# A change to a kernel

A Trainium2 kernel in Tile. Each change is traced through the code before it is run; then its result is given, and at the end why.

## The inputs

From the reference program:

~~~python
D_MODEL = 1024
BATCH = 1
SEQ = 512
DEPTH = 2
GRID_W = 64
CTX_LEN = 256
N_MIXERS = 3
N_HEADS = 16
N_KV_HEADS = 4
HEAD_DIM = 64
Q_PER_KV = N_HEADS // N_KV_HEADS
WINDOW = 128
ATTN_BLOCK = 128
ATTN_SCALE = HEAD_DIM ** -0.5
ROPE_BASE = 10000.0
ROPE_FREQS = HEAD_DIM // 4
CHUNK = 128
GMLP_WIDTH = D_MODEL
GMLP_GROUPS = 8
GMLP_GROUP_DIM = GMLP_WIDTH // GMLP_GROUPS
CONV_WIDTH = 3
N_EXPERTS = 16
N_EXPERT_GROUPS = 4
EXPERTS_PER_GROUP = N_EXPERTS // N_EXPERT_GROUPS
TOP_K = 2
D_EXPERT = 512
MOE_BLOCK = 128
ALPHA = (2 * DEPTH) ** 0.25
BETA = (8 * DEPTH) ** -0.25
LN_EPS = 1e-5
kernel_name = "hybrid_dit_interleaved_moe"
_drawn_inputs = setup_inputs
def setup_inputs(seed: int = 0) -> dict:
    key = jax.random.key(seed)
    keys = jax.random.split(key, 32)
    kgen = (keys[i] for i in range(32))
    D = D_MODEL
    def nrm(shape, scale):
        return jax.random.normal(next(kgen), shape, jnp.float32) * scale
    n_a = len(range(0, DEPTH, N_MIXERS))
    n_b = len(range(1, DEPTH, N_MIXERS))
    n_c = len(range(2, DEPTH, N_MIXERS))
    qkv_width = (N_HEADS + 2 * N_KV_HEADS) * HEAD_DIM
    return {
        "x": nrm((BATCH, SEQ, D), 1.0),
        "c": nrm((BATCH, D), 1.0),
        "ctx": nrm((BATCH, CTX_LEN, D), 1.0),
        "c_ctx": nrm((D,), 1.0),
        "w_mod": nrm((DEPTH, D, 6 * D), 0.5 * D ** -0.5),
        "b_mod": nrm((DEPTH, 6 * D), 0.02),
        "ln1_g": 1.0 + nrm((DEPTH, D), 0.02),
        "ln1_b": nrm((DEPTH, D), 0.02),
        "ln2_g": 1.0 + nrm((DEPTH, D), 0.02),
        "ln2_b": nrm((DEPTH, D), 0.02),
        "router_w": nrm((D, N_EXPERTS), D ** -0.5),
        "router_bias": nrm((N_EXPERTS,), 0.01),
        "moe_w1": nrm((DEPTH, N_EXPERTS, D, D_EXPERT), D ** -0.5),
        "moe_w3": nrm((DEPTH, N_EXPERTS, D, D_EXPERT), D ** -0.5),
        "moe_w2": nrm((DEPTH, N_EXPERTS, D_EXPERT, D), BETA * D_EXPERT ** -0.5),
        "a_w_qkv": nrm((n_a, D, qkv_width), D ** -0.5),
        "a_w_o": nrm((n_a, N_HEADS * HEAD_DIM, D), BETA * (N_HEADS * HEAD_DIM) ** -0.5),
        "a_sink": nrm((n_a, N_HEADS), 0.5),
        "b_w_in": nrm((n_b, D, 2 * GMLP_WIDTH), D ** -0.5),
        "b_b_in": nrm((n_b, 2 * GMLP_WIDTH), 0.02),
        "b_ln_g": 1.0 + nrm((n_b, GMLP_WIDTH), 0.02),
        "b_ln_b": nrm((n_b, GMLP_WIDTH), 0.02),
        "b_w_s": nrm((n_b, GMLP_GROUPS, CHUNK, CHUNK), 0.5 * CHUNK ** -0.5),
        "b_b_s": 1.0 + nrm((n_b, CHUNK, GMLP_GROUPS), 0.02),
        "b_w_out": nrm((n_b, GMLP_WIDTH, D), BETA * GMLP_WIDTH ** -0.5),
        "c_w_in": nrm((n_c, D, 3 * D), D ** -0.5),
        "c_w_conv": nrm((n_c, CONV_WIDTH, D), CONV_WIDTH ** -0.5),
        "c_w_out": nrm((n_c, D, D), BETA * D ** -0.5),
    }
def setup_inputs(seed=0):
    import zlib
    import numpy as np
    out = dict(_drawn_inputs(seed))
    spreads = {}
    factors = {'ctx': 5.907,
     'b_mod': 3.123,
     'a_sink': 64.0,
     'b_b_in': 8.0,
     'b_ln_g': 64.0,
     'b_ln_b': 64.0,
     'b_b_s': 38.935,
     'router_bias': 2.708}
    for name, (base, spread) in spreads.items():
        noise = np.random.default_rng([zlib.crc32(name.encode()), seed]).standard_normal(out[name].shape)
        drawn = base * np.exp(spread * noise) if base else spread * noise
        out[name] = jnp.asarray(drawn.astype(out[name].dtype))
    for name, factor in factors.items():
        out[name] = (out[name] * factor).astype(out[name].dtype)
    return out
~~~

## The kernel

This version passes the check below. Parts that the changes do not touch are left out, as marked.

~~~python
import math
from contextlib import ExitStack
import concourse.bass as bass
import concourse.tile as tile
from concourse import mybir
from concourse._compat import with_exitstack
F32 = mybir.dt.float32
F32R = mybir.dt.float32r
BF = mybir.dt.bfloat16
I32 = mybir.dt.int32
AF = mybir.ActivationFunctionType
OP = mybir.AluOpType
AX = mybir.AxisListType
ALPHA = 4.0 ** 0.25
EPS = 1e-5
D = 1024
T = 512
NT = 4
E = 16
NB, NX = 23, 14
NEG = -1.0e30
OOB = 16384.0
MD = 2
MLS, MLR = 6, 12
NS, NP, NU = 28, 12, 8
C_ID, C_COS, C_SIN, C_T16, C_PAIR, C_MISC, C_IOTA, C_KEEP = 0, 128, 384, 640, 896, 912, 944, 1072
C_MP, C_MN, C_TRI, C_SEL, C_SELX, C_END = 1072, 1200, 1328, 1456, 1584, 1712
def make_consts():
    import numpy as np
    a = np.zeros((128, C_END), np.float32)
    i = np.arange(128)
# ... lines 32 to 40 left out
    sgn = np.tile(np.concatenate([-np.ones(16), np.ones(16)]), 2)[None, :]
    a[:, C_COS:C_COS + 256] = cos.reshape(4, 128, 64).transpose(1, 0, 2).reshape(128, 256)
    a[:, C_SIN:C_SIN + 256] = (sin * sgn).reshape(4, 128, 64).transpose(1, 0, 2).reshape(128, 256)
    a[:, C_IOTA:C_IOTA + 128] = i[None, :]
    a[:, C_TRI:C_TRI + 128] = (i[:, None] < i[None, :])
    a[:, C_SEL:C_SEL + 128] = (i % 32 == 0)[:, None]
# ... lines 47 to 57 left out
def hybrid_kernel(ctx: ExitStack, tc: tile.TileContext, A, out, dbg=None, stop=None):
    nc = tc.nc
    dbg = dbg or {}
    V, SC, PE, GP, SP = nc.vector, nc.scalar, nc.tensor, nc.gpsimd, nc.sync
    cst = ctx.enter_context(tc.tile_pool(name="cst", bufs=1))
    S = ctx.enter_context(tc.tile_pool(name="s", bufs=NS))
    XP = ctx.enter_context(tc.tile_pool(name="xp", bufs=6))
    sm = ctx.enter_context(tc.tile_pool(name="sm", bufs=1))
    ps = ctx.enter_context(tc.tile_pool(name="ps", bufs=2, space=bass.MemoryType.PSUM))
    dr = ctx.enter_context(tc.tile_pool(name="dr", bufs=1, space=bass.MemoryType.DRAM))
    pass
    uid = [0]
    def nid():
        uid[0] += 1
        return uid[0]
    def slot(shape, dt=F32, nm="s"):
        return S.tile(shape, dt, name=f"{nm}{nid()}", tag="s")
    def xslot(shape, dt=F32, nm="x"):
        return XP.tile(shape, dt, name=f"{nm}{nid()}", tag="x")
    def pslot():
        return PP[0].tile([128, 640], F32, name=f"P{nid()}", tag="P")
    def hslot(shape, dt=F32, nm="h"):
        return PP[0].tile(shape, dt, name=f"{nm}{nid()}", tag="h")
    def uslot(shape, dt=F32, nm="u"):
        return PP[0].tile(shape, dt, name=f"{nm}{nid()}", tag="u")
    def psA():
        return ps.tile([128, 1024], F32, name=f"pa{nid()}", tag="A", bufs=2)
    def psB():
        return ps.tile([128, 512], F32, name=f"pb{nid()}", tag="B", bufs=2)
    def psT(dt=F32):
        return ps.tile([128, 512], dt, name=f"pt{nid()}", tag="T", bufs=2)
    def small(shape, dt=F32, nm="m", bufs=2):
        return sm.tile(shape, dt, name=f"{nm}_{nid()}", tag=nm, bufs=bufs)
    def tt2(shape, dt=F32, nm="t"):
        return sm.tile(shape, dt, name=f"{nm}_{nid()}", tag="t2", bufs=9)
# ... lines 93 to 103 left out
    def moe_pieces(l):
        r = []
        for i in range(E):
            if i >= NX:
                r += [("moe", l, i - 1, j) for j in range(8, 12)]
            r += [("moe", l, i, j) for j in range(8)]
            if 0 < i < NX:
                r += [("moe", l, i - 1, j) for j in range(8, 12)]
        return r + [("moe", l, E - 1, j) for j in range(8, 12)]
# ... lines 113 to 117 left out
    KSPLIT = ("qkv", "wo", "moe", "winv", "winu", "wout")
    raws, pairs, wdma = {}, {}, [None]
    issued, nsplit = [0], [0]
    LS, LR = [4], [8]
# ... lines 122 to 147 left out
    def col(i):
        return i - 2 if i < E - 1 else NB - 2
    def fetch(l, c, j):
        R = RT[l]
# ... lines 152 to 163 left out
    def split(src):
        hi = slot([128, 1024], F32R, "wh")
        lo = slot([128, 1024], F32R, "wl")
        SC.copy(hi, src)
        V.tensor_sub(lo, src, hi.bitcast(F32))
        return hi, lo
# ... lines 170 to 184 left out
    def raw(*p):
        i = pos[p]
        used.add(i)
        issue(i + 1)
        return raws[p]
    def hl(*p):
        ensure_split(pos[p] + 1)
        return pairs[p]
    def adv(*p):
        i = pos[p]
        issue(i + 1 + LR[0])
        ensure_split(i + 1 + LS[0])
        issue(i + 1 + LS[0] + LR[0])
    zero = cst.tile([128, 128], F32, name="zero")
    GP.memset(zero, 0.0)
    cc = cst.tile([128, C_KEEP], F32, name="cc")
# ... lines 201 to 203 left out
    cvec = cst.tile([128, 16], F32, name="cvec")
    SC.dma_start(cvec, A["cvec"])
    bcol = cst.tile([128, 2, 48], F32, name="bcol")
    SC.dma_start(bcol, A["bcol"])
    sinkv = cst.tile([128, 16], F32, name="sinkv")
    SC.dma_start(sinkv, A["sink"].to_broadcast([128, 16]))
    rb = cst.tile([128, 16], F32, name="rb")
    SC.dma_start(rb, A["rbias"].to_broadcast([128, 16]))
    rw = cst.tile([128, 8, 16], F32, name="rw")
    SC.dma_start(rw, A["rw"])
    binu = cst.tile([128, 8], F32, name="binu")
    SC.dma_start(binu, A["binu"])
    binv, g2, b2 = [], [], []
    gcol = cst.tile([128, 16], F32, name="gcol")
    SC.dma_start(gcol, A["gcol"])
    lncol = cst.tile([128, 2, 4, 8], F32, name="lncol")
    SC.dma_start(lncol, A["lncol"])
    onesf = cst.tile([128, 128], F32, name="onesf")
    GP.memset(onesf, 1.0)
    idf = cc[:, C_ID:C_ID + 128]
    cs = cst.tile([128, 8, 32], F32, name="cs")
    SC.activation(cs[:, :, 0:16], cvec[:, 0:8, None].to_broadcast([128, 8, 16]), AF.Silu)
    SC.activation(cs[:, :, 16:32], cvec[:, 8:16, None].to_broadcast([128, 8, 16]), AF.Silu)
    sel2 = cst.tile([128, 2], F32R, name="sel2")
    V.tensor_copy(sel2[:, 0:1], ct[:, C_SEL - C_KEEP:C_SEL - C_KEEP + 1])
    V.tensor_copy(sel2[:, 1:2], ct[:, C_SELX - C_KEEP:C_SELX - C_KEEP + 1])
    idr = cst.tile([128, 128], F32R, name="idr")
    V.tensor_copy(idr, idf)
    idb = cst.tile([128, 128], BF, name="idb")
    V.tensor_copy(idb, idf)
    mk = cst.tile([128, 2, 128], BF, name="mk")
    V.tensor_copy(mk.rearrange("p a b -> p (a b)"), ct[:, C_MP - C_KEEP:C_MP - C_KEEP + 256])
    iotab = cst.tile([128, 128], BF, name="iotab")
    V.tensor_copy(iotab, cc[:, C_IOTA:C_IOTA + 128])
    trib = cst.tile([128, 128], BF, name="trib")
    V.tensor_copy(trib, ct[:, C_TRI - C_KEEP:C_TRI - C_KEEP + 128])
    onesb = cst.tile([128, 128], BF, name="onesb")
    V.memset(onesb, 1.0)
    selr = cst.tile([128, 128], F32R, name="selr")
    V.tensor_copy(selr, ct[:, C_SEL - C_KEEP:C_SEL - C_KEEP + 128])
    nsink = cst.tile([128, 16], F32, name="nsink")
    V.tensor_scalar(nsink, sinkv, -1.0, None, op0=OP.mult)
    aux = cst.tile([128, 4, 4], BF, name="aux")
# ... lines 247 to 250 left out
    mdr = dr.tile([8, D], F32, name="mdr")
    hdr = dr.tile([T, D], F32, name="hdr")
    ydr = dr.tile([NB * 128, D], F32, name="ydr")
    mcol = cst.tile([128, 16, 2], F32, name="mcol")
    mv = [cst.tile([128, 48], F32, name=f"mv{l}") for l in range(2)]
# ... lines 256 to 305 left out
    def load_row(ap, nm="row", alloc=slot):
        t = alloc([128, D], F32, nm)
        SC.dma_start(t, ap.to_broadcast([128, D]))
        return t
# ... lines 310 to 315 left out
    def hsplit(src, hi, lo, k, col, n):
        g, b = mcol[:, 8 + k, col:col + 1], mcol[:, k, col:col + 1]
        tmp = tt2([128, 512], F32, "ht")[:, :n]
        V.tensor_scalar(tmp, src, g, b, op0=OP.mult, op1=OP.add)
        SC.activation(hi, src, AF.Identity, bias=b, scale=g)
        V.tensor_sub(lo, tmp, hi.bitcast(F32))
    cT, hT = {}, {}
    att = ExitStack()
    PP = [att.enter_context(tc.tile_pool(name="ph", bufs=8))]
# ... lines 325 to 340 left out
    def proj(p, h, i, w, c):
        r = slice(i * 128, (i + 1) * 128)
        for j in range(4):
            wh, wl = hl(w, 4 * c + j)
            for kk in range(2):
                k = 2 * j + kk
                hh, hlo = h[k]
                o = slice(kk * 512, kk * 512 + 512)
                PE.matmul(p, hh[:, r], wh[:, o], start=(k == 0), stop=False)
                PE.matmul(p, hh[:, r], wl[:, o], start=False, stop=False)
                PE.matmul(p, hlo[:, r], wh[:, o], start=False, stop=(k == 7))
# ... lines 352 to 372 left out
    def flush():
        while todo:
            todo.pop(0)()
# ... lines 376 to 389 left out
        V.tensor_tensor(kl, kv_, kh.bitcast(F32), op=OP.subtract)
        def tail():
            for s, src in ((0, kh), (1, kl)):
                pt = psT(F32R)
                for g in range(4):
                    PE.transpose(pt[:, g * 128:(g + 1) * 128], src[:, g].rearrange("p a d -> p (a d)"), idr)
                pv = pt.bitcast(F32).rearrange("p (g n) -> p g n", g=4)
                cp = SC.copy if s == 0 else V.tensor_copy
                if i < 4:
                    for b in range(2):
                        cp(kT[s][b][:, :, i * 128:(i + 1) * 128], pv[:, 2 * b:2 * b + 2])
                else:
                    cp(kTc[s][:, :, (i - 4) * 128:(i - 3) * 128], pv)
# ... lines 403 to 407 left out
    def gem(n):
        for _ in range(n):
            if nmod[0] < 96:
                gemt(nmod[0] // 48, nmod[0] % 48)
                nmod[0] += 1
# ... lines 413 to 424 left out
        def tail():
            for s in range(2):
                pt = psT(F32R)
                for h in range(4):
                    PE.transpose(pt[:, h * 128:(h + 1) * 128], qbs[s][:, h].rearrange("p a d -> p (a d)"), idr)
                (SC.copy if s == 0 else V.tensor_copy)(qT[c, t][:, s * 4:s * 4 + 4, :],
                                                       pt.bitcast(F32).rearrange("p (g n) -> p g n", g=4))
# ... lines 432 to 440 left out
    OT = {}
    LR[0] = 6
    def att_unit(t, p, prev):
# ... lines 444 to 447 left out
        P = {}
# ... lines 449 to 477 left out
    def att_pv(t, p, P, kbs, es):
# ... lines 479 to 485 left out
        for i, kb in enumerate(kbs):
            tl = slot([128, 2, 512], F32, "PT")
            for a in range(2):
# ... lines 489 to 492 left out
                if a == 0:
                    yield
            def mm(i=i, kb=kb, tl=tl):
                for a in range(2):
                    g = 2 * p + a
                    PE.matmul(po[a * 64:(a + 1) * 64, :], Vt[kb // 3][:, kb % 3, g * 64:(g + 1) * 64], tl[:, a, :],
                              start=(i == 0), stop=(i == nb - 1), skip_group_check=True)
# ... lines 500 to 505 left out
        for a in range(2):
            PE.matmul(pr[a * 64:(a + 1) * 64, :], onesf[:, 0:64], dg[a].rearrange("p h n -> p (h n)"),
                      start=True, stop=True, skip_group_check=True)
        rs = tt2([128, 512], F32, "rs_")
        SC.copy(rs, pr)
        OT[t, p] = slot([128, 2, 512], F32R, "OT")
        V.tensor_mul(rs, po, rs)
        SC.copy(OT[t, p][:, 0, :], rs)
        V.tensor_sub(OT[t, p][:, 1, :], rs, OT[t, p][:, 0, :].bitcast(F32))
    att.close()
    PP[0] = att.enter_context(tc.tile_pool(name="pp", bufs=NP))
# ... lines 517 to 522 left out
    for _ in att_pv(*prev):
        pass
    gem(96)
    [dump(f"OT{t}{p}", OT[t, p].bitcast(F32).rearrange("p b c -> p (b c)")) for t in range(4) for p in range(2)]
    if stop == "attn": return
    att.close()
    PP[0] = ctx.enter_context(tc.tile_pool(name="pu", bufs=NU))
    def ln_stats(z, w):
        st = small([128, 2, 6], F32, w + "st")
        for i in range(2):
            V.bn_stats(st[:, i, :], z[:, i * 512:(i + 1) * 512])
        return ln_rstd(st, w)
    def ln_rstd(st, w):
        mv = small([128, 2], F32, w + "mv")
        V.bn_aggr(mv, st)
        v = small([128, 3], F32, w + "nv")
        V.tensor_scalar(v[:, 0:1], mv[:, 1:2], EPS, None, op0=OP.add)
        y = small([128, 1], F32, w + "ny")
        yi = y.bitcast(I32)
        V.tensor_scalar(yi, v[:, 0:1].bitcast(I32), 1, None, op0=OP.arith_shift_right)
        V.tensor_scalar(yi, yi, -1, 0x5F3759DF, op0=OP.mult, op1=OP.add)
        V.tensor_scalar(v[:, 1:2], v[:, 0:1], 0.25, None, op0=OP.mult)
        V.tensor_scalar(v[:, 2:3], v[:, 0:1], 0.0625, None, op0=OP.mult)
        u = small([128, 1], F32, w + "nu")
        for i in range(3):
            V.scalar_tensor_tensor(u, y, v[:, i:i + 1], y, op0=OP.mult, op1=OP.mult)
            V.scalar_tensor_tensor(y, u, -3.0, y, op0=OP.add, op1=OP.mult)
        V.tensor_scalar(y, y, -0.125, None, op0=OP.mult)
        nmr = small([128, 1], F32, w + "nm")
        V.scalar_tensor_tensor(nmr, mv[:, 0:1], -1.0, y, op0=OP.mult, op1=OP.mult)
        return y, nmr
    RT = {}
    def ln1_rows(l):
        ga = load_row(mdr[l * 4:l * 4 + 1, :], alloc=uslot)
        G = load_row(mdr[l * 4 + 2:l * 4 + 3, :], alloc=uslot)
        B = load_row(mdr[l * 4 + 1:l * 4 + 2, :], alloc=uslot)
        g1 = load_row(A["ln1_g"][l:l + 1, :], alloc=uslot)
        b1 = load_row(A["ln1_b"][l:l + 1, :], alloc=uslot)
        t = uslot([128, D], F32, "row")
        GP.tensor_mul(t, G, b1)
        GP.tensor_add(B, B, t)
        V.tensor_mul(G, G, g1)
        SC.mul(g1, g1, ALPHA)
        SC.mul(b1, b1, ALPHA)
        gc = small([128, 8], F32, "gc")
        bc = small([128, 8], F32, "bc")
        V.tensor_mul(gc, mv[l][:, 32:40], lncol[:, l, 0, :])
        V.tensor_mul(bc, mv[l][:, 32:40], lncol[:, l, 1, :])
        V.tensor_add(bc, bc, mv[l][:, 24:32])
        rwg = small([128, 8, 16], F32, "rwg", 1)
        V.tensor_tensor(rwg, rw, gc[:, :, None].to_broadcast([128, 8, 16]), op=OP.mult)
        p = psT()
        for k in range(8):
            PE.matmul(p[:, 0:16], onesf, rwg[:, k, :], start=(k == 0), stop=(k == 7))
        q = psT()
        for k in range(8):
            PE.matmul(q[:, 0:16], bc[:, k:k + 1].to_broadcast([128, 128]), rw[:, k, :], start=(k == 0), stop=(k == 7))
        R = {}
        R["rwg"] = rwg
        R["se"] = small([128, 16], F32, "Rse", 1)
        R["be"] = small([128, 16], F32, "Rbe", 1)
        V.tensor_copy(R["se"], p[:, 0:16])
        V.tensor_copy(R["be"], q[:, 0:16])
        R["sel"] = small([128, 4, 16], BF, "Rsel", 1)
        R["key"] = small([128, 4, 16], F32, "Rkey", 1)
        R["gw"] = small([128, 4, 16], F32, "Rgw", 1)
        R["gi"] = small([128, NB + 1], I32, "Rgi", 1)
        R["gc"], R["bc"] = gc, bc
        RT[l] = R
        return ga, g1, b1, G, B
    def out_half(l, name, n, lh, x, ga, t, lg):
        p = psA()[:, 0:512]
        for j in range(4):
            wh, wl = hl(name, 4 * n + j)
            for i in range(2):
                c = j * 2 + i
                o = slice(i * 512, i * 512 + 512)
                PE.matmul(p, lh(t, c, 0), wh[:, o], start=(c == 0), stop=False)
                PE.matmul(p, lh(t, c, 0), wl[:, o], start=False, stop=False)
                PE.matmul(p, lh(t, c, 1), wh[:, o], start=False, stop=(c == 7))
        ns = slice(n * 512, n * 512 + 512)
        tmp = tt2([128, 512], F32, "oz")
        V.tensor_mul(tmp, p, ga[:, ns])
        V.scalar_tensor_tensor(x[:, ns], x[:, ns], ALPHA, tmp, op0=OP.mult, op1=OP.add)
        def logits():
            pt = psT()
            for k in range(4):
                PE.transpose(pt[:, k * 128:(k + 1) * 128], x[:, n * 512 + k * 128:n * 512 + (k + 1) * 128], idf)
            zt = tt2([128, 512], F32, "zt")
            SC.copy(zt, pt)
            for k in range(4):
                PE.matmul(lg[:, t * 16:(t + 1) * 16], zt[:, k * 128:(k + 1) * 128], RT[l]["rwg"][:, n * 4 + k, :],
                          start=(t + n + k == 0), stop=(n + k == 4), skip_group_check=True)
        return logits
    def route(l, s, t):
        R = RT[l]
        pair = cc[:, C_PAIR:C_PAIR + 16].rearrange("p (a b) -> p a b", a=4)
        ss = small([128, 4, 4], F32, "rss")
        V.tensor_tensor(ss.rearrange("p g e -> p (g e)"), s, rb, op=OP.add)
        def order(v, n, r, a, b):
            vj = v[:, :, None, :].to_broadcast([128, n, 4, 4])
            vi = v[:, :, :, None].to_broadcast([128, n, 4, 4])
            V.tensor_tensor(a, vj, vi, op=OP.is_equal)
            V.tensor_tensor(a, a, pair[:, None, :, :].to_broadcast([128, n, 4, 4]), op=OP.mult)
            V.tensor_tensor(b, vj, vi, op=OP.is_gt)
            V.tensor_add(a, a, b)
            V.tensor_reduce(r, a, axis=AX.X, op=OP.add)
        rank = small([128, 4, 4], F32, "rrk")
        order(ss, 4, rank, small([128, 4, 4, 4], F32, "ra", 1), small([128, 4, 4, 4], F32, "rb", 1))
        w2 = small([128, 4, 4], F32, "rw2")
        V.scalar_tensor_tensor(w2, rank, 1.5, ss, op0=OP.is_lt, op1=OP.mult)
        gs = small([128, 1, 4], F32, "rgs")
        V.tensor_reduce(gs[:, 0, :], w2, axis=AX.X, op=OP.add)
        rg = small([128, 1, 4], F32, "rrg")
        order(gs, 1, rg, small([128, 1, 4, 4], F32, "rc", 1), small([128, 1, 4, 4], F32, "rd", 1))
        V.tensor_scalar(rg, rg, 0.5, None, op0=OP.is_lt)
        sel = R["sel"][:, t, :]
        V.scalar_tensor_tensor(sel.rearrange("p (g e) -> p g e", g=4), rank, 1.5,
                               rg[:, 0, :, None].to_broadcast([128, 4, 4]), op0=OP.is_lt, op1=OP.mult)
        if t == 0:
            R["pp"] = psB()
            R["oh"] = tt2([128, 4, 128], F32, "oh0")
        o = R["pp"][:, t * 16:(t + 1) * 16]
        PE.matmul(o, trib, sel, start=(t == 0), stop=(t == 0), skip_group_check=True)
        for a in range(t):
            PE.matmul(o, onesb, R["sel"][:, a, :], start=False, stop=(a == t - 1), skip_group_check=True)
        key = R["key"][:, t, :]
        V.scalar_tensor_tensor(key, o, 1.0, sel, op0=OP.add, op1=OP.mult)
        V.tensor_scalar(key, key, -1.0, None, op0=OP.add)
        R["fence"] = [V.tensor_scalar(R["oh"][:, t, :], cc[:, C_IOTA:C_IOTA + 128], key[:, 0:1], None, op0=OP.is_equal)]
    def plan(l):
        R = RT[l]
        ND = NB - 1
        iota = small([128, ND], F32, "pii", 1)
        pp = psB()[:, :16]
        for t in range(4):
            PE.matmul(pp, onesb, R["sel"][:, t, :], start=(t == 0), stop=(t == 3))
        nb = small([128, 16], F32, "pnb", 1)
        t1 = small([128, 16], F32, "pt1", 1)
        V.tensor_scalar(nb, pp, 128.5, None, op0=OP.is_gt)
        for lim in (256.5, 384.5):
            V.scalar_tensor_tensor(nb, pp, lim, nb, op0=OP.is_gt, op1=OP.add)
        V.scalar_tensor_tensor(nb[:, 2:], pp[:, 2:], 0.5, nb[:, 2:], op0=OP.is_gt, op1=OP.add)
        V.tensor_scalar(nb[:, 1:2], nb[:, 1:2], 1.0, None, op0=OP.add)
        cum = small([128, 16], F32, "pcu", 1)
        q = tt2([128, 16, 16], F32, "pq")
        V.tensor_tensor(q, cc[:, C_T16:C_T16 + 256].rearrange("p (a b) -> p a b", a=16),
                        nb[:, None, :].to_broadcast([128, 16, 16]), op=OP.mult)
        V.tensor_reduce(cum, q, axis=AX.X, op=OP.add)
        V.tensor_scalar(cum, cum, 1.0, None, op0=OP.add)
        top = small([128, 1], F32, "ptp", 1)
        V.tensor_scalar(top, cum[:, 0:1], 16.0, None, op0=OP.max)
        V.tensor_copy(iota[:, :-2], cc[:, C_MISC + 8 + 2:C_MISC + 8 + NB - 1])
        V.tensor_scalar(iota[:, -2:-1], top, -2.0, None, op0=OP.add)
        V.tensor_scalar(iota[:, -1:], top, -1.0, None, op0=OP.add)
        L = tt2([128, ND, 15], F32, "pL")
# ... lines 679 to 682 left out
        V.tensor_reduce(eb, L, axis=AX.X, op=OP.add)
        V.tensor_scalar(fl, eb, 14.5, -16.0, op0=OP.is_gt, op1=OP.mult)
        V.scalar_tensor_tensor(eb, eb, 1.0, fl, op0=OP.add, op1=OP.add)
# ... lines 686 to 692 left out
        def rows():
# ... lines 694 to 699 left out
            Q = small([128, 4, 16], F32, "pQ", 1)
            V.scalar_tensor_tensor(Q[:, :, 0:1], m, t1[:, 0:1], k0, op0=OP.mult, op1=OP.add)
            V.tensor_tensor(Q[:, :, 1:], R["key"][:, :, 1:], t1[:, None, 1:].to_broadcast([128, 4, 15]), op=OP.add)
            V.scalar_tensor_tensor(Q, Q, 4096.0, R["sel"], op0=OP.add, op1=OP.mult)
# ... lines 704 to 732 left out
        def gates():
            s, g, is_a = R["s"], R["gw"], R["isa"]
            den = small([128, 4], F32, "rdn", 1)
            V.tensor_mul(g, s, R["sel"])
            V.tensor_reduce(den, g, axis=AX.X, op=OP.add)
            V.reciprocal(den, den)
            V.tensor_tensor(g, g, den[:, :, None].to_broadcast([128, 4, 16]), op=OP.mult)
            R["g"] = small([128, 2, 4], F32, "pg", 1)
            V.tensor_mul(is_a, is_a, g)
            V.tensor_reduce(R["g"][:, 0, :], is_a, axis=AX.X, op=OP.add)
            V.tensor_sub(is_a, g, is_a)
            V.tensor_reduce(R["g"][:, 1, :], is_a, axis=AX.X, op=OP.add)
        return rows, gates
    def slots(l, i0, i1, eng=V):
        R = RT[l]
# ... lines 748 to 765 left out
    def gather(gi, xg=None):
        if xg is None:
            xg = uslot([128, D], F32, "xg")
        GP.memset(xg, 0.0)
        last[0] = GP.indirect_dma_start(out=xg, out_offset=None, in_=hdr,
                                        in_offset=bass.IndirectOffsetOnAxis(ap=gi, axis=0),
                                        bounds_check=T - 1, oob_is_err=False)
        return xg
    def to_xT(xg, xt=None):
        xt = xt or [uslot([128, 8, 128], F32R, "xt") for _ in range(2)]
        for a in range(2):
            pt = psT()
            for k in range(4):
                c = (a * 4 + k) * 128
                PE.transpose(pt[:, k * 128:(k + 1) * 128], xg[:, c:c + 128], idf)
            d = slice(a * 4, a * 4 + 4)
            pv = pt.rearrange("p (k n) -> p k n", k=4)
            SC.copy(xt[0][:, d, :], pv)
            V.tensor_sub(xt[1][:, d, :], pv, xt[0][:, d, :].bitcast(F32))
        return xt
    def pick(l, t, x):
        R = RT[l]
        if t == 0:
            R["xp"] = psA()
        for c in range(8):
            PE.matmul(R["xp"][:, c * 128:(c + 1) * 128], x[:, c * 128:(c + 1) * 128], R["oh"][:, t, :],
                      start=(t == 0 and c % 4 == 0), stop=(t == 3), skip_group_check=True)
    def first_xT(l):
        R = RT[l]
        xt = [uslot([128, 8, 128], F32R, "xt") for _ in range(2)]
# ... lines 796 to 804 left out
        return xt
    def gemm1(xt, get, adv):
        p = psA()
        for k in range(8):
            w = get(k)
            for a, b in ((0, 0), (0, 1), (1, 0)):
                for n in range(2):
                    ns = slice(n * 512, n * 512 + 512)
                    PE.matmul(p[:, ns], xt[a][:, k, :], w[b][:, ns], start=(k == 0 and a + b == 0),
                              stop=(k == 7 and a == 1))
            adv(k)
        return p
    def glu(p):
        s = tt2([128, 512], F32, "si")
        SC.activation(s, p[:, :512], AF.Silu)
        V.tensor_mul(s, s, p[:, 512:])
        return s
    def to_hT(s):
        pt = psT()
        for k in range(4):
            PE.transpose(pt[:, k * 128:(k + 1) * 128], s[:, k * 128:(k + 1) * 128], idf)
        hh = tt2([128, 512], F32R, "hh")
        hlo = tt2([128, 512], F32R, "hl")
        SC.copy(hh, pt)
        V.tensor_sub(hlo, pt, hh.bitcast(F32))
        return hh, hlo
    def store(l, i, py, gf, ys=None):
# ... lines 832 to 843 left out
    def collect(l, a, lim=NB * 128):
        R = RT[l]
        for t in range(4):
            GP.indirect_dma_start(out=R["y"][t, a], out_offset=None, in_=ydr[:lim],
                                  in_offset=bass.IndirectOffsetOnAxis(ap=R["row"][:, a, t:t + 1], axis=0),
                                  bounds_check=lim - 1, oob_is_err=False)
    def combine(l, X):
        R = RT[l]
        for t in range(4):
            R["y"][t, 0] = slot([128, D], F32, "y")
        collect(l, 0)
        for t in range(4):
            with tc.issue_after(last_dve[0].ins):
                V.scalar_tensor_tensor(X[t], R["y"][t, 1], R["g"][:, 1, t:t + 1], X[t], op0=OP.mult, op1=OP.add)
        for a in (0,):
            for t in range(4):
                V.scalar_tensor_tensor(X[t], R["y"][t, a], R["g"][:, a, t:t + 1], X[t], op0=OP.mult, op1=OP.add)
    def gemm2(ht, get, adv):
        py = [psB(), psB()]
        for k in range(4):
            w = get(8 + k)
            for a, b in ((0, 0), (0, 1), (1, 0)):
                for n in range(2):
                    PE.matmul(py[n], ht[a][:, k * 128:(k + 1) * 128], w[b][:, n * 512:n * 512 + 512],
                              start=(k == 0 and a + b == 0), stop=(k == 3 and a == 1))
            adv(8 + k)
        return py
    def moe(l, rest):
        R = RT[l]
        gf = load_row(mdr[l * 4 + 3:l * 4 + 4, :], alloc=xslot)
        xt = first_xT(l)
        slots(l, 1, 2)
        pend = None
        LS[0], LR[0] = 2, MLR
        def fin():
            i, ht = pend
            py = gemm2(ht, lambda j: hl("moe", l, i, j), lambda j: adv("moe", l, i, j))
            store(l, i if i < NX else i + NB - E, py, gf)
        for i in range(E):
            last_two = i >= NX
            if i == NX:
                xg = gather(R["gi"][:, NB:NB + 1], xo)
            elif i + 1 < NX:
                xg = gather(R["gi"][:, col(i + 1) + 2:col(i + 1) + 3])
                if i < 2:
                    with tc.issue_after(last[0].ins):
                        rest(2 * i, 2 * i + 2)
            if i == NX - 1:
# ... lines 892 to 894 left out
                                        skip_runtime_bounds_check_because=why)
            if i == 0:
                rows, gates = plan(l)
            p = gemm1(xt, lambda j: hl("moe", l, i, j), lambda j: adv("moe", l, i, j))
            s = glu(p)
            if i + 1 < E:
                xt = to_xT(xg if i + 1 != NX else xo)
            if i == 0:
                rows()
# ... lines 904 to 915 left out
            if i == NX - 1:
                more(l, gf, xo, xt)
            if i == NX:
                R["y"] = {(t, 1): slot([128, D], F32, "y") for t in range(4)}
                collect(l, 1, (NB - 1) * 128)
        limit[0] = len(pieces)
        if l == 0:
            issue(pos["winv", 3] + 1)
            binv.append(load_row(A["binv"], alloc=uslot))
        else:
            g2.append(load_row(A["ln2_g"][1:2, :]))
            b2.append(load_row(A["ln2_b"][1:2, :]))
    def more(l, gf, xo, xt):
        R = RT[l]
# ... lines 930 to 934 left out
        def part(i, j):
            hi, lo = w[i, j] = pre[j % 3]
            SC.copy(hi, ring[l, j])
            V.tensor_sub(lo, ring[l, j], hi.bitcast(F32))
        def block(i):
# ... lines 940 to 943 left out
            for k in range(8):
                part(i, k + 2)
                fetch(l, i - 1, k + 2)
                for a, b in ((0, 0), (0, 1), (1, 0)):
                    for h in range(2):
                        hs = slice(h * 512, h * 512 + 512)
                        PE.matmul(p[:, hs], xt[a][:, k, :], w[i, k][b][:, hs], start=(k == 0 and a + b == 0),
                                  stop=(k == 7 and a == 1))
            s = glu(p)
            ht = to_hT(s)
            to_xT(xo, xt)
            def ahead(j):
                part(i + (j + 2) // 12, (j + 2) % 12)
                if j < 10:
                    fetch(l, i - 1, j + 2)
            py = gemm2(ht, lambda j: w[i, j], ahead)
            store(l, i, py, gf, ys)
        part(NX, 0)
        part(NX, 1)
        with tc.If(n > E):
            block(NX)
            for i in range(NX + 1, NB - 2):
                with tc.If(n > i + 2):
                    block(i)
        for j in range(2):
            pairs["moe", l, NX, j] = w[NX, j]
        nsplit[0] = pos["moe", l, NX, 1] + 1
    def mix_out(l, name, X, lh):
        ga, g1, b1, G, B = ln1_rows(l)
        for j in range(8):
            hl(name, j)
        LS[0], LR[0] = 0, 8
        s = small([128, 4, 16], F32, "rs", 1)
        lg = psB()[:, 0:64]
        st = small([128, 4, 2, 6], F32, "ast", 1)
        for n in range(2):
            for t in range(4):
                f = out_half(l, name, n, lh, X[t], ga, t, lg)
                V.bn_stats(st[:, t, n, :], X[t][:, n * 512:(n + 1) * 512])
                f()
                if n:
                    x = X[t]
                    rstd, nmr = ln_rstd(st[:, t], "a")
                    def sig(t=t, rstd=rstd, nmr=nmr):
                        R = RT[l]
                        u = small([128, 16], F32, "ru")
                        V.scalar_tensor_tensor(u, R["se"], nmr, R["be"], op0=OP.mult, op1=OP.add)
                        V.scalar_tensor_tensor(u, lg[:, t * 16:(t + 1) * 16], rstd, u, op0=OP.mult, op1=OP.add)
                        SC.activation(s[:, t, :], u, AF.Sigmoid)
                    sig()
                    SC.activation(x, x, AF.Identity, bias=nmr, scale=rstd)
                    def to_h(t=t, x=x):
                        h = uslot([128, D], F32, "h")
                        for ns in [slice(0, 1024)] if t < 3 else [slice(0, 512), slice(512, 1024)]:
                            V.tensor_mul(h[:, ns], x[:, ns], G[:, ns])
                            (V if t == 3 else GP).tensor_add(h[:, ns], h[:, ns], B[:, ns])
                        SC.dma_start(hdr[t * 128:(t + 1) * 128, :], h)
                    route(l, s[:, t, :], t)
                    if t < 3:
                        to_h()
                    if t == 3:
                        for a in range(3):
                            pick(l, a, X[a])
            adv(name, 4 * n + 3)
        RT[l]["s"] = s
        to_h()
        pick(l, 3, X[3])
        def rest(t0, t1):
            for t in range(t0, t1):
                GP.tensor_mul(X[t], X[t], g1)
                GP.tensor_add(X[t], X[t], b1)
                dump(f"x{2 * l + 1}_{t}", X[t])
        return rest
    X0 = [xslot([128, D], F32, "x") for _ in range(4)]
    for t in range(4):
        SC.dma_start(X0[t], A["x"][t])
    rest = mix_out(0, "wo", X0, lambda t, c, s: OT[t, c // 4][:, s, (c % 4) * 128:(c % 4 + 1) * 128])
    if stop == "mix0": return
    moe(0, rest)
    X = X0
    lg2 = load_row(A["ln2_g"][0:1, :], alloc=uslot)
    lb2 = load_row(A["ln2_b"][0:1, :], alloc=uslot)
    for j in range(4):
        hl("winv", j)
    gc = small([128, 8], F32, "gc2", 1)
    bc = small([128, 8], F32, "bc2", 1)
# ... lines 1030 to 1035 left out
    def pre(t):
        x = X[t]
        rstd, nmr = ln_stats(x, "b")
        SC.activation(x, x, AF.Identity, bias=nmr, scale=rstd)
        ts = slice(t * 128, (t + 1) * 128)
# ... lines 1041 to 1058 left out
    def vhalf(t, n):
        ns = slice(n * 512, n * 512 + 512)
        p = psB()
        proj(p, gk, t, "winv", n)
        v = vv[t][:, ns]
        V.tensor_add(v, p, binv[0][:, ns])
        SC.activation(v, v, AF.Gelu_apprx_tanh)
    def vnorm(t):
        v = vv[t]
        rstd, nmr = ln_stats(v, "c")
        SC.activation(v, v, AF.Identity, bias=nmr, scale=rstd)
# ... lines 1070 to 1103 left out
        SC.activation(uT, p, AF.Gelu_apprx_tanh, bias=binu[:, f:f + 1])
# ... lines 1105 to 1123 left out
        rstd, nmr = ln_stats(x, "b")
        SC.activation(x, x, AF.Identity, bias=nmr, scale=rstd)
# ... lines 1126 to 1154 left out
    moe = np.empty((2, E, 12, 128, 1024), np.float32)
# ... lines 1156 to 1170 left out
def kernel(**inputs):
    import concourse.bacc as _bacc
    from concourse.bass_utils import run_bass_kernel_spmd as _run
    nc = _bacc.Bacc("TRN2", target_bir_lowering=False, num_devices=1)
    arrays = host_arrays(inputs)
    A = {k: nc.dram_tensor("in_" + k, a.shape, mybir.dt.from_np(a.dtype), kind="ExternalInput").ap()
         for k, a in arrays.items()}
    out = nc.dram_tensor("out_x", (1, T, D), F32, kind="ExternalOutput").ap()
    with tile.TileContext(nc, schedule_with_timeline_sim=True) as tc:
        hybrid_kernel(tc, A, out)
    r = _run(nc, [{"in_" + k: a for k, a in arrays.items()}], core_ids=[0])
    return r.results[0]["out_x"]
~~~

## The check

Each version is built for the chip and then run in the instruction-level simulator with its race detector on. The run must end, and the outputs must be finite and agree with the reference within bounds. A version can fail by a data race, a semaphore race, a deadlock, NaN or inf, wrong values, a read of memory that it has not written, or a refusal by the build. The simulator fills memory that was never written with NaN and refuses most reads of bytes that still belong to an earlier tile. Tile gives a tile its slot at its first write; tiles of one tag take their slots in the order in which the code first writes them, while other ready work may be reordered; a deadlock over slots is found when the kernel is built.

## Change 1, to the kernel above

~~~diff
--- before.py
+++ after.py
@@ -1,5 +1,5 @@
 import math
-from contextlib import ExitStack
+from contextlib import ExitStack, contextmanager
 import concourse.bass as bass
 import concourse.tile as tile
 from concourse import mybir
@@ -21,6 +21,7 @@
 NEG = -1.0e30
 OOB = 16384.0
 MD = 2
+PRE = 4
 MLS, MLR = 6, 12
 NS, NP, NU = 28, 12, 8
 C_ID, C_COS, C_SIN, C_T16, C_PAIR, C_MISC, C_IOTA, C_KEEP = 0, 128, 384, 640, 896, 912, 944, 1072
@@ -533,24 +534,48 @@
             V.bn_stats(st[:, i, :], z[:, i * 512:(i + 1) * 512])
         return ln_rstd(st, w)
     def ln_rstd(st, w):
+        for r in rstd_steps(st, w):
+            pass
+        return r
+    def rstd_steps(st, w):
         mv = small([128, 2], F32, w + "mv")
         V.bn_aggr(mv, st)
+        yield
         v = small([128, 3], F32, w + "nv")
         V.tensor_scalar(v[:, 0:1], mv[:, 1:2], EPS, None, op0=OP.add)
+        yield
         y = small([128, 1], F32, w + "ny")
         yi = y.bitcast(I32)
         V.tensor_scalar(yi, v[:, 0:1].bitcast(I32), 1, None, op0=OP.arith_shift_right)
+        yield
         V.tensor_scalar(yi, yi, -1, 0x5F3759DF, op0=OP.mult, op1=OP.add)
         V.tensor_scalar(v[:, 1:2], v[:, 0:1], 0.25, None, op0=OP.mult)
         V.tensor_scalar(v[:, 2:3], v[:, 0:1], 0.0625, None, op0=OP.mult)
+        yield
         u = small([128, 1], F32, w + "nu")
         for i in range(3):
             V.scalar_tensor_tensor(u, y, v[:, i:i + 1], y, op0=OP.mult, op1=OP.mult)
+            yield
             V.scalar_tensor_tensor(y, u, -3.0, y, op0=OP.add, op1=OP.mult)
+            yield
         V.tensor_scalar(y, y, -0.125, None, op0=OP.mult)
+        yield
         nmr = small([128, 1], F32, w + "nm")
         V.scalar_tensor_tensor(nmr, mv[:, 0:1], -1.0, y, op0=OP.mult, op1=OP.mult)
-        return y, nmr
+        yield y, nmr
+    @contextmanager
+    def in_order(*engines):
+        traced = nc.cur_bb.bb.instructions
+        n = len(traced)
+        yield
+        before = {}
+        for i in traced[n:]:
+            for e in engines:
+                if i.engine == e.engine:
+                    if e in before:
+                        tc.add_manual_dep(i, before[e].name, mybir.DependencyInfo(
+                            mybir.DependencyClass.NoSync, mybir.DependencyReason.DATA), reason="order")
+                    before[e] = i
     RT = {}
     def ln1_rows(l):
         ga = load_row(mdr[l * 4:l * 4 + 1, :], alloc=uslot)
@@ -590,8 +615,7 @@
         R["gc"], R["bc"] = gc, bc
         RT[l] = R
         return ga, g1, b1, G, B
-    def out_half(l, name, n, lh, x, ga, t, lg):
-        p = psA()[:, 0:512]
+    def out_mm(name, n, lh, t, p):
         for j in range(4):
             wh, wl = hl(name, 4 * n + j)
             for i in range(2):
@@ -600,56 +624,76 @@
                 PE.matmul(p, lh(t, c, 0), wh[:, o], start=(c == 0), stop=False)
                 PE.matmul(p, lh(t, c, 0), wl[:, o], start=False, stop=False)
                 PE.matmul(p, lh(t, c, 1), wh[:, o], start=False, stop=(c == 7))
+                if c in (2, 5):
+                    yield
+    def residual(p, x, n, ga, st):
         ns = slice(n * 512, n * 512 + 512)
         tmp = tt2([128, 512], F32, "oz")
         V.tensor_mul(tmp, p, ga[:, ns])
         V.scalar_tensor_tensor(x[:, ns], x[:, ns], ALPHA, tmp, op0=OP.mult, op1=OP.add)
-        def logits():
-            pt = psT()
-            for k in range(4):
-                PE.transpose(pt[:, k * 128:(k + 1) * 128], x[:, n * 512 + k * 128:n * 512 + (k + 1) * 128], idf)
-            zt = tt2([128, 512], F32, "zt")
-            SC.copy(zt, pt)
-            for k in range(4):
-                PE.matmul(lg[:, t * 16:(t + 1) * 16], zt[:, k * 128:(k + 1) * 128], RT[l]["rwg"][:, n * 4 + k, :],
-                          start=(t + n + k == 0), stop=(n + k == 4), skip_group_check=True)
-        return logits
-    def route(l, s, t):
+        V.bn_stats(st, x[:, ns])
+    def logits(l, n, t, x, lg):
+        pt = psT()
+        for k in range(4):
+            PE.transpose(pt[:, k * 128:(k + 1) * 128], x[:, n * 512 + k * 128:n * 512 + (k + 1) * 128], idf)
+        zt = tt2([128, 512], F32, "zt")
+        SC.copy(zt, pt)
+        yield
+        for k in range(4):
+            PE.matmul(lg[:, t * 16:(t + 1) * 16], zt[:, k * 128:(k + 1) * 128], RT[l]["rwg"][:, n * 4 + k, :],
+                      start=(t + n + k == 0), stop=(n + k == 4), skip_group_check=True)
+    def experts_of(l, s, t):
         R = RT[l]
         pair = cc[:, C_PAIR:C_PAIR + 16].rearrange("p (a b) -> p a b", a=4)
         ss = small([128, 4, 4], F32, "rss")
         V.tensor_tensor(ss.rearrange("p g e -> p (g e)"), s, rb, op=OP.add)
+        yield
         def order(v, n, r, a, b):
             vj = v[:, :, None, :].to_broadcast([128, n, 4, 4])
             vi = v[:, :, :, None].to_broadcast([128, n, 4, 4])
             V.tensor_tensor(a, vj, vi, op=OP.is_equal)
+            V.tensor_tensor(b, vj, vi, op=OP.is_gt)
+            yield
             V.tensor_tensor(a, a, pair[:, None, :, :].to_broadcast([128, n, 4, 4]), op=OP.mult)
-            V.tensor_tensor(b, vj, vi, op=OP.is_gt)
+            yield
             V.tensor_add(a, a, b)
+            yield
             V.tensor_reduce(r, a, axis=AX.X, op=OP.add)
+            yield
         rank = small([128, 4, 4], F32, "rrk")
-        order(ss, 4, rank, small([128, 4, 4, 4], F32, "ra", 1), small([128, 4, 4, 4], F32, "rb", 1))
+        a, b = (small([128, 4, 4, 4], F32, x) for x in ("ra", "rb"))
+        yield from order(ss, 4, rank, a, b)
         w2 = small([128, 4, 4], F32, "rw2")
         V.scalar_tensor_tensor(w2, rank, 1.5, ss, op0=OP.is_lt, op1=OP.mult)
+        yield
         gs = small([128, 1, 4], F32, "rgs")
         V.tensor_reduce(gs[:, 0, :], w2, axis=AX.X, op=OP.add)
+        yield
         rg = small([128, 1, 4], F32, "rrg")
-        order(gs, 1, rg, small([128, 1, 4, 4], F32, "rc", 1), small([128, 1, 4, 4], F32, "rd", 1))
+        yield from order(gs, 1, rg, a[:, :1], b[:, :1])
         V.tensor_scalar(rg, rg, 0.5, None, op0=OP.is_lt)
-        sel = R["sel"][:, t, :]
-        V.scalar_tensor_tensor(sel.rearrange("p (g e) -> p g e", g=4), rank, 1.5,
+        yield
+        V.scalar_tensor_tensor(R["sel"][:, t, :].rearrange("p (g e) -> p g e", g=4), rank, 1.5,
                                rg[:, 0, :, None].to_broadcast([128, 4, 4]), op0=OP.is_lt, op1=OP.mult)
+        yield
+    def count(l, t):
+        R = RT[l]
         if t == 0:
             R["pp"] = psB()
             R["oh"] = tt2([128, 4, 128], F32, "oh0")
         o = R["pp"][:, t * 16:(t + 1) * 16]
-        PE.matmul(o, trib, sel, start=(t == 0), stop=(t == 0), skip_group_check=True)
+        PE.matmul(o, trib, R["sel"][:, t, :], start=(t == 0), stop=(t == 0), skip_group_check=True)
         for a in range(t):
             PE.matmul(o, onesb, R["sel"][:, a, :], start=False, stop=(a == t - 1), skip_group_check=True)
+    def places(l, t):
+        R = RT[l]
         key = R["key"][:, t, :]
-        V.scalar_tensor_tensor(key, o, 1.0, sel, op0=OP.add, op1=OP.mult)
+        V.scalar_tensor_tensor(key, R["pp"][:, t * 16:(t + 1) * 16], 1.0, R["sel"][:, t, :], op0=OP.add, op1=OP.mult)
+        yield
         V.tensor_scalar(key, key, -1.0, None, op0=OP.add)
-        R["fence"] = [V.tensor_scalar(R["oh"][:, t, :], cc[:, C_IOTA:C_IOTA + 128], key[:, 0:1], None, op0=OP.is_equal)]
+        yield
+        R["fV"] = V.tensor_scalar(R["oh"][:, t, :], cc[:, C_IOTA:C_IOTA + 128], key[:, 0:1], None, op0=OP.is_equal)
+        yield
     def plan(l):
         R = RT[l]
         ND = NB - 1
@@ -895,7 +939,11 @@
                                         skip_runtime_bounds_check_because=why)
             if i == 0:
                 rows, gates = plan(l)
-            p = gemm1(xt, lambda j: hl("moe", l, i, j), lambda j: adv("moe", l, i, j))
+            with ExitStack() as order:
+                if i == 0:
+                    order.enter_context(tc.issue_after(R["fV"].ins))
+                    order.enter_context(tc.issue_after(R["fA"].ins))
+                p = gemm1(xt, lambda j: hl("moe", l, i, j), lambda j: adv("moe", l, i, j))
             s = glu(p)
             if i + 1 < E:
                 xt = to_xT(xg if i + 1 != NX else xo)
@@ -976,38 +1024,74 @@
         s = small([128, 4, 16], F32, "rs", 1)
         lg = psB()[:, 0:64]
         st = small([128, 4, 2, 6], F32, "ast", 1)
-        for n in range(2):
-            for t in range(4):
-                f = out_half(l, name, n, lh, X[t], ga, t, lg)
-                V.bn_stats(st[:, t, n, :], X[t][:, n * 512:(n + 1) * 512])
-                f()
-                if n:
-                    x = X[t]
-                    rstd, nmr = ln_rstd(st[:, t], "a")
-                    def sig(t=t, rstd=rstd, nmr=nmr):
-                        R = RT[l]
-                        u = small([128, 16], F32, "ru")
-                        V.scalar_tensor_tensor(u, R["se"], nmr, R["be"], op0=OP.mult, op1=OP.add)
-                        V.scalar_tensor_tensor(u, lg[:, t * 16:(t + 1) * 16], rstd, u, op0=OP.mult, op1=OP.add)
-                        SC.activation(s[:, t, :], u, AF.Sigmoid)
-                    sig()
-                    SC.activation(x, x, AF.Identity, bias=nmr, scale=rstd)
-                    def to_h(t=t, x=x):
-                        h = uslot([128, D], F32, "h")
-                        for ns in [slice(0, 1024)] if t < 3 else [slice(0, 512), slice(512, 1024)]:
-                            V.tensor_mul(h[:, ns], x[:, ns], G[:, ns])
-                            (V if t == 3 else GP).tensor_add(h[:, ns], h[:, ns], B[:, ns])
-                        SC.dma_start(hdr[t * 128:(t + 1) * 128, :], h)
-                    route(l, s[:, t, :], t)
-                    if t < 3:
-                        to_h()
-                    if t == 3:
-                        for a in range(3):
-                            pick(l, a, X[a])
-            adv(name, 4 * n + 3)
-        RT[l]["s"] = s
-        to_h()
-        pick(l, 3, X[3])
+        R = RT[l]
+        def to_h(t):
+            h = uslot([128, D], F32, "h")
+            GP.tensor_mul(h, X[t], G)
+            GP.tensor_add(h, h, B)
+            SC.dma_start(hdr[t * 128:(t + 1) * 128, :], h)
+        def done(*steps):
+            steps = list(steps)
+            r = None
+            while steps:
+                for g in list(steps):
+                    try:
+                        v = next(g)
+                        r = v if v else r
+                    except StopIteration:
+                        steps.remove(g)
+            return r
+        for t in range(4):
+            p = psA()[:, 0:512]
+            done(out_mm(name, 0, lh, t, p))
+            residual(p, X[t], 0, ga, st[:, t, 0, :])
+            done(logits(l, 0, t, X[t], lg))
+        adv(name, 3)
+        for j in range(PRE):
+            hl("moe", l, 0, j)
+        R["s"] = s
+        none = lambda: iter(())
+        with in_order(PE, V, SC):
+            for t in range(6):
+                a, b = t - 1, t - 2
+                if 0 <= a < 4:
+                    residual(p, X[a], 1, ga, st[:, a, 1, :])
+                    lt = logits(l, 1, a, X[a], lg)
+                else:
+                    lt = none()
+                if 0 < b < 4 and t < 5:
+                    count(l, b - 1)
+                if t < 4:
+                    p = psA()[:, 0:512]
+                    mm = out_mm(name, 1, lh, t, p)
+                elif t == 4:
+                    mm = (pick(l, i, X[i]) for i in range(2))
+                else:
+                    mm = none()
+                next(mm, None)
+                next(lt, None)
+                next(mm, None)
+                r = done(rstd_steps(st[:, a], "a") if 0 <= a < 4 else none(),
+                         places(l, b - 1) if 0 < b and t < 5 else none(),
+                         experts_of(l, s[:, b, :], b) if b >= 0 else none())
+                done(lt)
+                if 0 <= a < 4:
+                    rstd, nmr = r
+                    u = small([128, 16], F32, "ru")
+                    V.scalar_tensor_tensor(u, R["se"], nmr, R["be"], op0=OP.mult, op1=OP.add)
+                    V.scalar_tensor_tensor(u, lg[:, a * 16:(a + 1) * 16], rstd, u, op0=OP.mult, op1=OP.add)
+                    SC.activation(s[:, a, :], u, AF.Sigmoid)
+                    R["fA"] = SC.activation(X[a], X[a], AF.Identity, bias=nmr, scale=rstd)
+                    to_h(a)
+                done(mm)
+                if t == 4:
+                    count(l, 2)
+                    done(places(l, 2))
+                    pick(l, 2, X[2])
+            count(l, 3)
+            done(places(l, 3))
+            pick(l, 3, X[3])
+        adv(name, 7)
         def rest(t0, t1):
             for t in range(t0, t1):
                 GP.tensor_mul(X[t], X[t], g1)
~~~

### Trace

1. Hunks in order.
- Imports gain `contextmanager`, and `PRE = 4` is added.
- `ln_rstd` becomes a wrapper over the generator `rstd_steps`. It keeps tags `amv`, `anv`, `any`, `anu`, `anm`.
- `in_order` adds NoSync edges between consecutive traced instructions of an engine.
- `out_half` splits into `out_mm` (yields after c = 2 and 5), `residual` and `logits` (one yield).
- `route` splits into `experts_of`, `count` (PSUM tag B, `R["pp"]`, `R["oh"]` in tag t2) and `places` (writes `key` and `R["oh"][:, t, :]`, sets `R["fV"]`). Tags `rc` and `rd` go, and `ra` and `rb` get two slots.
- `gemm1` at i == 0 is wrapped in two `issue_after` blocks.
- `mix_out` becomes a first-half loop, a prefetch of four expert pairs, then a six-trip software pipeline with `pick` moved into trips 4 and 5.

2. `rstd_steps`. Does the wrapper return the pair? Its last yield is `yield y, nmr`, every earlier one yields None, and `for r in rstd_steps(st, w): pass` leaves r at that last value. In `done`, `r = v if v else r` keeps the only truthy value, since the other generators yield None. The arithmetic is unchanged, and y, u and v are written before each is read.

3. `in_order`. Can an edge point backwards? It walks `traced[n:]` in trace order and links each instruction to the previous one of the same engine, so each edge agrees with program order. Data edges drawn by Tile also follow program order, so these edges alone make no cycle. The order of the trace now fixes the order on PE, V and SC, which makes the code order decisive.

4. First half, n = 0. For t = 0..3, `done(out_mm(name, 0, lh, t, p))` exhausts the matmuls, `residual` reads p, and `logits` transposes x. The first logits matmul carries `start=(t + n + k == 0)`, true once; the Trainium skill says first_mm clears written bits over the whole bank and quadrants, so later matmuls into fresh columns of `lg` overwrite and then accumulate. `lg` has one bank and `pp` the other of tag B, as two slots of 2 KiB allow.

5. Prefetch. `hl("moe", l, 0, j)` for j = 0..3 needs eight slots of tag s. At layer 0, eight OT tiles and eight `wo` pairs (16 tiles) make 24 of 28. Pairs 0..3 have had their last reader at n = 0, so eight can be recycled: 8 + 8 + 8 = 24 live. What `issue` and `ensure_split` hold besides is not printed, so this goes no further.

6. The pipeline by hand, with a = t - 1 and b = t - 2.
- t = 0: a = -1, b = -2. `out_mm` for row tile 0 runs, with no residual and no experts.
- t = 1: residual on tile 0 with the p left by trip 0, then matmuls for tile 1, rstd for 0, and sigmoid writing `s[:, 0, :]`. `X[0]` is normalized.
- t = 2: residual on tile 1 and `experts_of(l, s[:, 0, :], 0)`, whose s was written one trip earlier. `R["sel"][:, 0]` is written.
- t = 3: b = 1. `count(l, 0)` creates pp and oh, `places(l, 0)` runs inside `done` and writes `R["oh"][:, 0, :]`, and experts of tile 1 write sel 1.
- t = 4: b = 2. `residual` on tile 3, `count(l, 1)`, then `mm = (pick(l, i, X[i]) for i in range(2))`.

7. Is every `oh` slice written before its pick at t = 4? The printed order after `mm` is set is `next(mm, None)`, `next(lt, None)`, `next(mm, None)`, then `r = done(... places(l, b - 1) ...)`. A generator expression runs one `pick` for each next. The first next runs `pick(l, 0, X[0])`; slice 0 was written at t = 3. The second next runs `pick(l, 1, X[1])`, whose eight matmuls take `R["oh"][:, 1, :]` as the moving operand. The only writer of slice 1 is `places(l, 1)`, with b - 1 = 1, and that first holds at t = 4, inside the `done` that follows. At t = 3 it was `places(l, 0)`; no earlier trip passes 1. So the read of slice 1 precedes its write in program order.

8. Could Tile move the write ahead? Its dependencies come from access order as traced: a read followed by a write gives a write-after-read edge, so the write is held behind the matmuls instead. The PE order from `in_order` also fixes pick 1 in its traced place. Nothing else writes these bytes under this name: `R["oh"]` is made once by `tt2([128, 4, 128], F32, "oh0")` in `count` at t = 0 and is never memset.

9. What do the bytes hold? `oh` spans 4 x 128 x 4 = 2048 bytes per partition in tag t2, a ring of nine slots of at least that size. `zt` and `oz` from four first-half tiles and the second half have already used the ring. `oh` took its slot at its first write, slice 0 at t = 3, so bytes 512..1023 still belong to an earlier t2 tile, or were never written. The read is refused or gives stale data or NaN; the refusal comes at the read itself, before any product reaches an output.

10. The later picks. At t = 4 after `done(mm)`, `count(l, 2)`, `done(places(l, 2))` and `pick(l, 2, X[2])` stand in the right order. After t = 5, `count(l, 3)`, `done(places(l, 3))` and `pick(l, 3, X[3])` do as well. Only slice 1 is early. `xp` is allocated by pick 0 with start at c % 4 == 0, one per bank, so its grouping is sound.

11. Remaining places. `order(gs, 1, rg, a[:, :1], b[:, :1])` reuses a and b after their last reads. `sel` 1 is written at t = 3 before `count(l, 1)` at t = 4. GP touches only h, X, G and B in SBUF, which suits GpSimd. `R["fV"]` and `R["fA"]` are set before `gemm1` reads them; whether a left-out line still uses `R["fence"]` is not visible.

12. Weighing. The early `pick(l, 1, ...)` is certain on every schedule in the first layer, since trace order and dependencies hold it before `places(l, 1)`. Slot pressure and a leftover `fence` rest on unseen lines. A refused read of bytes not written under the `oh` tile is the expected first failure; wrong values or NaN would be only a later consequence.

Verdict before the run: it reads memory that it has not written, or goes out of bounds (chance of passing: 4 in 100).

### Result

The version read memory that it had not written, or went out of bounds.

~~~text
RuntimeError: Attempt to read data for sbuf tensor oh0_729_3281 (id: 532) accessed memory that's potentially conflicting with
  - zt_682_3027 (line 93, id: 493)
~~~

## Trying a fix

Step 7 found it, with step 9: `oh0_729_3281` is read where `zt_682_3027` still holds the bytes, both of tag `t2`, at the second `next(mm, None)` of trip 4. Pick 1 has to follow `places(l, 1)`; the spot before `count(l, 2)` keeps pick 0 overlapped.

~~~diff
--- before.py
+++ after.py
@@ -1066,5 +1066,5 @@
                     mm = out_mm(name, 1, lh, t, p)
                 elif t == 4:
-                    mm = (pick(l, i, X[i]) for i in range(2))
+                    mm = (pick(l, i, X[i]) for i in range(1))
                 else:
                     mm = none()
@@ -1086,4 +1086,5 @@
                 done(mm)
                 if t == 4:
+                    pick(l, 1, X[1])
                     count(l, 2)
                     done(places(l, 2))
~~~

Each of the four picks now follows the `places` call that writes its slice, and pick 0 still opens the two banks of `xp`. The second `next(mm, None)` finds an exhausted generator and returns its default. The build had already ended, so a missing key or slot deadlock is unlikely, and no tile or slot is added. The moved matmuls change the PE chain, and values after the refused read are untested; that is the remaining risk. Chance of passing: 90 in 100.

The patched version passed the check.

The run confirms that the version passes once pick 1 stands behind `done(mm)`; the patched version was not run on a chip. The patch cures the fault: slice 1 is now written before its read. It gives up the placing of pick 1 ahead of the vector steps of trip 4, while pick 0 stays early. Under `in_order`, pick 1 now also follows the logits matmuls that `done(lt)` traces, an order that the data of slice 1 does not ask for. The picks of slices 2 and 3 already followed their `places` calls.

## Why change 1 failed

The rule that decides is the check's: most reads of bytes that still belong to an earlier tile are refused, the read of `R["oh"][:, 1, :]` by pick's matmuls among them. A slot goes to the whole tile at its first write, so the write of slice 0 gives no data to slice 1. Before the change `route` wrote each `oh` slice, and `pick` ran for slices 0 to 2 only after `route` at t == 3.

By the code a chip would be harmed too: stale `zt` values would serve as the selection matrix and spoil `R["xp"]` (not run).

The trace in hindsight. The forecast was right, and step 7 decided it; steps 8 and 9 carried it to the refusal and hold. One detail of step 1 is false: it moves `pick` into trips 4 and 5, but trip 5 has `mm = none()` and `pick(l, 3, X[3])` stands after the loop, as step 10 says; the verdict does not rest on it. Step 5 stopped at unprinted `issue` and `ensure_split` lines, and step 11 at a possible use of `fence`; the patched version, which keeps the prefetch and does not set `fence`, passes, so neither made it fail.

To carry over. When work is moved into a software pipeline driven by generators, run each `next` by hand and check that every slice it reads was written in an earlier statement or trip, since the first write of one slice does not cover the rest of the tile.
